# A change to a kernel

A Trainium2 kernel in Tile. Each change is traced through the code before it is run; then its result is given, and at the end why.

## The inputs

From the reference program:

~~~python
D_MODEL = 1024
BATCH = 1
SEQ = 256
DEPTH = 2
N_A = DEPTH // 2
N_B = DEPTH - N_A
MEM_LEN = 256
MEM_HEADS = 4
MEM_DH = D_MODEL // (2 * MEM_HEADS)
MEM_WIDTH = MEM_HEADS * MEM_DH
GLA_HEADS = 4
GLA_DV = D_MODEL // (2 * GLA_HEADS)
GLA_DK = GLA_DV // 2
GLA_QK = GLA_HEADS * GLA_DK
GLA_V = GLA_HEADS * GLA_DV
GLA_RANK = 16
GLA_TAU = 16.0
GLA_CHUNK = 64
NSA_HEADS = 8
NSA_GROUPS = 2
NSA_HPG = NSA_HEADS // NSA_GROUPS
NSA_DH = D_MODEL // (2 * NSA_HEADS)
NSA_WIDTH = NSA_HEADS * NSA_DH
KV_WIDTH = NSA_GROUPS * NSA_DH
CMP_BLOCK = 32
CMP_STRIDE = 16
CMP_HIDDEN = 256
SEL_BLOCK = 64
SEL_TOPN = 16
WINDOW = 512
Q_BLOCK = 128
FFN_DIM = ((8 * D_MODEL // 3 + 127) // 128) * 128
CONV_WIDTH = 3
EPS = 1e-6
A_PROJ = 2 * GLA_QK + 2 * GLA_V + GLA_RANK + MEM_WIDTH
B_PROJ = NSA_WIDTH + 3 * NSA_HEADS + MEM_WIDTH
SHARED_KV_PROJ = 6 * KV_WIDTH
F32 = jnp.float32
DEPTH_2 = 1
CHUNK = 64
N_META = 16
D_MIX = D_MODEL
D_ATTN = D_MIX // 2
HEAD_DIM = 64
D_POOL = D_MIX - D_ATTN
def setup_inputs(seed=0):
    out = dict(first_inputs(seed))
    for name, value in second_inputs(seed + 1).items():
        if name != "x":
            out[name + "_2"] = value
    return out
def setup_inputs(seed=0):
    import zlib
    import numpy as np
    out = dict(_drawn_inputs(seed))
    spreads = {}
    factors = {'g_mem': 8.0,
     'conv_b': 7.468,
     'a_b_alpha': 8.0,
     'a_g_head': 5.127,
     'g_kv': 8.0,
     'pe_k': 8.0,
     'pe_v': 2.681,
     'q_norm_w_2': 6.156,
     'k_norm_w_2': 8.0}
    for name, (base, spread) in spreads.items():
        noise = np.random.default_rng([zlib.crc32(name.encode()), seed]).standard_normal(out[name].shape)
        drawn = base * np.exp(spread * noise) if base else spread * noise
        out[name] = __import__('jax').numpy.asarray(drawn.astype(out[name].dtype))
    for name, factor in factors.items():
        out[name] = (out[name] * factor).astype(out[name].dtype)
    return out
~~~

## The kernel

This version passes the check below. Parts that the changes do not touch are left out, as marked.

~~~python
import numpy as np
import concourse.bass as bass
import concourse.tile as tile
from concourse import mybir
FT = mybir.dt.float32
FR = mybir.dt.float32r
I32 = mybir.dt.int32
U8 = mybir.dt.uint8
AF = mybir.ActivationFunctionType
OP = mybir.AluOpType
AX = mybir.AxisListType
PSUM = bass.MemoryType.PSUM
D, T, KD, META, LT, FF, NF = 1024, 256, 8, 16, 272, 2816, 22
EPS = 1e-6
NEG = -3.0e38
# ... lines 16 to 22 left out
def _std(name, l, c0):
    return _blk(name, l, [(c0, 128)])
def _half(name, l, c0):
    return [_blk(name, l, [(c0, 512)])]
def _down(name, l, m):
    return _blk(name, l, [(m * 128, 128)], 0, 22)
ALR = _blk("a_w_in", 0, [(1536, 16), (-1, 16)])
GLC = _blk("b_w_in", 0, [(512 + 3 * (4 * g + j) + c, 1) for c in range(3) for j in range(4) for g in range(2)]
           + [(-1, 8)])
FGC = _blk("w_in_2", 0, [(1536, 8), (-1, 24)])
def _bq(j):
    return _blk("b_w_in", 0, [(64 * j, 64), (64 * (4 + j), 64)])
VSW = _blk("w_kv", None, [(3 * 128, 128), (5 * 128, 128)])
def _consts():
    c = {}
# ... lines 38 to 44 stand in the diff
        j, t = i[:, None], i[None, :]
        same = j // (2 * s) == t // (2 * s)
        second = (t % (2 * s)) >= s
        mid = (t // (2 * s)) * 2 * s + s
        lv.append((same & np.where(second, (j >= mid) & (j <= t), (j > t) & (j < mid))).astype(np.float32))
        mk.append((same & (j < mid)).astype(np.float32)[:, np.flatnonzero(second[0])])
    mk.append(np.eye(128, dtype=np.float32))
    c["mlev"] = np.concatenate(lv, 1)
    c["mpre"] = (i[:, None] <= i[None, :]).astype(np.float32)
    c["gmask"] = np.concatenate(mk, 1)
    t, s = i[:, None] + 128, np.arange(256)[None, :]
    c["dist"] = np.where(t >= s, t - s, 3.0e38).astype(np.float32)
    bc = []
    for tt in range(2):
        t = i[:, None, None, None] + 128 * tt
        j, g, n = np.arange(4)[None, :, None, None], np.arange(2)[None, None, :, None], np.arange(16)[None, None, None, :]
        d = t - (16 * n + 31)
        slope = 2.0 ** -(4.0 * g + j + 1.0)
        bc.append(np.where((d >= 0) & (n < 15), -slope * d, NEG).astype(np.float32).reshape(128, 128))
    c["distc"] = np.concatenate(bc, 1)
    c["hmask"] = (i[:, None] // 16 == np.arange(8)[None, :]).astype(np.float32)
    r = np.zeros((128, 128), np.float32)
# ... lines 67 to 70 left out
    c["four"] = (i[:, None] % 32 == np.arange(32)[None, :]).astype(np.float32)
    r = np.zeros((128, 128), np.float32)
    r[:16] = np.tile(np.eye(16, dtype=np.float32), (1, 8))
# ... lines 74 to 79 left out
for _k, _v in CONST.items():
    COFF[_k] = (_o, _v.shape[1])
    _o += _v.shape[1]
NCONST = _o
VOFF, _o = {}, 0
for _k, _n in (("g_mix0", 8), ("g_mix1", 8), ("g_ffn0", 8), ("g_ffn1", 8), ("g_mem0", 8), ("g_mem1", 8), ("g_kv", 8),
               ("g_final", 8), ("norm1", 8), ("norm2", 8), ("conv_w0", 66), ("conv_w1", 66), ("conv_b0", 22),
               ("conv_b1", 22), ("g_head", 1), ("qn", 1), ("kn", 1), ("pool_scale", 4), ("b_fg", 1), ("pe_k", 16),
               ("pe_v", 16)):
    VOFF[_k] = (_o, _n)
    _o += _n
NVEC = _o
class Ev:
    def __init__(self):
        self.t = None
class Slots:
    def __init__(self, tiles):
        self.free = [(0.0, i, t) for i, t in enumerate(tiles)]
# ... lines 98 to 104 stand in the diff
LNEXP, EXPTANH, SILU = "natural_log_exp_and_others", "exp_and_others", "silu_and_others"
TABLES = {"Exp": (LNEXP, EXPTANH), "Ln": (LNEXP,), "Silu": (SILU,), "Tanh": (EXPTANH,)}
LOAD, TICK = 1.3, 3.4
HOP = {"P": 0.2, "V": 0.13, "S": 0.17, "G": 0.17, "D": 0.1}
class Sched:
    def __init__(self, nc):
        self.nc, self.exp_set = nc, LNEXP
        self.at = dict.fromkeys("PVSGD", 0.0)
        self.threads, self.now, self.hop, self.n, self.table, self.busy = [], 0.0, 0.0, 0, None, {}
    def spawn(self, gen, prio=5):
        th = Thread(gen, prio, self.now + self.hop, self.n)
        self.n += 1
        self.threads.append(th)
        self.threads.sort(key=lambda x: (x.prio, x.n))
        self._advance(th, None)
        return th.done
    def set(self, ev):
        ev.t = self.now + self.hop
    def give(self, slots, tile):
        slots.free.append((self.now + self.hop, self.n, tile))
        self.n += 1
    def _advance(self, th, value):
        keep = self.now, self.hop
        self.now, self.hop = th.t, HOP.get(th.eng, 0.0)
        try:
            th.item = th.gen.send(value)
            if LOG is not None and isinstance(th.item, Slots): th.why = "slot " + str(th.item.free[0][2] if th.item.free else th.item.n)[:40]
            elif LOG is not None and not isinstance(th.item, Op): th.why = "ev"
        except StopIteration:
            th.item = None
            th.done.t = th.t
            self.threads.remove(th)
        self.now, self.hop = keep
    def _settle(self):
        moved = True
        while moved:
            moved = False
            for th in list(self.threads):
                it = th.item
                if it is None or isinstance(it, Op):
                    continue
                if isinstance(it, Slots):
                    if it.free:
                        best = min(it.free, key=lambda f: f[:2])
                        it.free.remove(best)
                        if best[0] > th.t:
                            th.t, th.eng = best[0], None
                        self._advance(th, best[2])
                        moved = True
                    continue
                evs = [it] if isinstance(it, Ev) else it
                if all(e.t is not None for e in evs):
                    last = max([e.t for e in evs], default=0.0)
                    if last > th.t:
                        th.t, th.eng = last, None
                    self._advance(th, None)
                    moved = True
    def tables(self, name):
# ... lines 163 to 168 stand in the diff
            dur *= 2
        left = dur
        while left > 0:
            n = min(left, (tick + 1) * TICK - start)
            self.busy[tick] = self.busy.get(tick, 0.0) + n * share
            left, start, tick = left - n, start + n, tick + 1
        return dur
    def run(self):
        while True:
            self._settle()
            best = None
            for th in self.threads:
# ... lines 181 to 196 stand in the diff
            else: it.fn()
            dur = it.dur if it.eng != "P" else self.array(cost, it.dur, it.share)
            self.at[it.eng] = cost + dur
            th.t, th.eng = cost + dur + it.lat, it.eng
            self._advance(th, None)
def _n(ap):
    n = 1
    for s in ap.shape[1:]:
        n *= s
    return n
class Eng:
    def __init__(self, name, eng):
        self.name, self.eng = name, eng
    def __getattr__(self, op):
        f = getattr(self.eng, op)
        def make(out, *a, **k):
            n = _n(out)
            table = None
            if self.name == "S":
                if op == "activation":
                    func = str(a[1]).split(".")[-1]
                    table = func if func in TABLES else None
# ... lines 219 to 221 left out
            elif self.name == "V":
                if op == "tensor_reduce":
                    n = _n(a[0])
                e = 1.04e-3
                if op == "reciprocal":
# ... lines 227 to 232 left out
            return Op(self.name, d, lambda: f(out, *a, **k), table=table)
# ... lines 234 to 236 left out
        self.ev, self.uses, self.hi, self.lo = Ev(), 0, None, None
def _plan():
    s = _std
# ... lines 240 to 256 left out
def _chunks(plan):
    out, n, size = [], 0, 0
    for i, b in enumerate(plan):
        m = sum(c for _, c in b[2])
# ... lines 261 to 270 left out
def _second_order():
    s = _std
    p = [FGC]
    for i in range(4):
        p += [s("w_in_2", 0, 512 + 128 * i), s("w_in_2", 0, 128 * i)]
    p += [s("w_in_2", 0, 1544 + 128 * i) for i in range(4)]
    p += [s("w_in_2", 0, 1024 + 128 * i) for i in range(4)]
    return p
class Weights:
    def __init__(self, sch, plan, dram, dma, V, S, raw, hi, lo):
        self.sch, self.plan, self.dram, self.dma, self.V, self.S = sch, plan, dram, dma, V, S
        self.raw, self.hi, self.lo = raw, hi, lo
        self.chunks, tiles = [], [[] for _ in plan]
        for n, ts in _chunks(plan):
            parts = [Piece() for _ in range(0, n, PIECE)]
            for i, _, o, m in ts:
# ... lines 287 to 289 left out
        self.blocks = list(zip(plan, tiles))[::-1]
# ... lines 291 to 293 left out
    def _loads(self):
        off = 0
        for c, (n, parts, landed) in enumerate(self.chunks):
# ... lines 297 to 304 left out
    def _cuts(self):
        for c in range(len(self.chunks)):
            yield self.chunks[c][2]
            n, parts, _, raw = self.chunks[c]
            left = [len(parts)]
            for i, p in enumerate(parts):
                p.hi = yield self.hi
                o, m = i * PIECE, min(PIECE, n - i * PIECE)
                yield self.S.copy(p.hi[:, :m], raw[:, o:o + m])
                self.sch.spawn(self._rest(p, raw, o, m, left), 4)
    def _rest(self, p, raw, o, m, left):
        p.lo = yield self.lo
        yield self.V.tensor_sub(p.lo[:, :m], raw[:, o:o + m], p.hi[:, :m].bitcast(FT))
# ... lines 318 to 322 left out
        have, tiles = self.blocks.pop()
# ... lines 324 to 330 left out
class Set:
    def __init__(self, pair, n=KD, w=T):
        self.pair, self.hi, self.lo = pair, pair[0][:, :, :w], pair[1][:, :, :w]
        self.ev = [Ev() for _ in range(n)]
def body(tc, io):
    from contextlib import ExitStack
    nc = tc.nc
    sch = Sched(nc)
    V, S, G = Eng("V", nc.vector), Eng("S", nc.scalar), Eng("G", nc.gpsimd)
    P = nc.tensor
    spawn, give = sch.spawn, sch.give
# ... lines 342 to 344 left out
    def slots(pl, n, shape, name, dt=FT):
        return Slots([pl.tile(shape, dt, name=f"{name}{i}") for i in range(n)])
    def dma(dst, src, q=None):
        n = _n(dst) * 4.0 * dst.shape[0]
        return Op("D", 0.05 + n / 370e3, lambda: (q or nc.sync).dma_start(dst, src), lat=2.0)
    def mmcost(lhsT, rhs):
        n = _n(rhs)
        if lhsT.dtype == FR:
            return 0.000425 * n if n >= 256 else 0.213
        return 0.0017 * n if n >= 128 else 0.02 + 0.0008 * _n(lhsT) + 0.0008 * n
    def pe(*calls, side=1):
        def fn():
            for o, a, b, s, e in calls:
                r = P.matmul(o, a, b, start=s, stop=e)
            return r
        cost = [mmcost(a, b) for _, a, b, _, _ in calls]
        op = Op("P", sum(cost) / side, fn)
        op.share = sum(c * a.shape[0] * _n(a) for c, (_, a, _, _, _) in zip(cost, calls)) / 16384.0 / op.dur
        op.n = len(calls)
        return op
    def tr(*calls):
        def fn():
            for o, a, b in calls:
                r = P.transpose(o, a, b)
            return r
        op = Op("P", 0.11 * len(calls), fn)
        op.share = calls[0][1].shape[0] * _n(calls[0][1]) / 16384.0
        op.n = len(calls)
        return op
    base = pool("base")
    W = Weights(sch, _plan(), io["w"], dma, V, S, slots(base, 2, [128, CHUNK], "wraw"),
                slots(base, NP, [128, PIECE], "whi", FR), slots(base, NP, [128, PIECE], "wlo", FR))
    sets = Slots([(base.tile([128, KD, LT], FR, name=f"xh{i}"), base.tile([128, KD, LT], FR, name=f"xl{i}"))
                  for i in range(2)])
    heads = (base.tile([128, KD, T], FR, name="ch"), base.tile([128, KD, T], FR, name="cl"))
    x = base.tile([128, KD, T], FT, name="x")
    mem = base.tile([128, KD, T], FT, name="mem")
    meta = base.tile([128, KD, META], FT, name="meta")
    vec = base.tile([128, NVEC], FT, name="vec")
    cst = base.tile([128, NCONST], FT, name="cst")
    sqs = slots(base, 3, [128, LT], "sqt")
    sums = slots(base, 3, [128, T], "sum")
    norms = Slots([(base.tile([128, 2], FT, name=f"nt{i}"), base.tile([128, T], FT, name=f"nb{i}")) for i in range(3)])
    tiny = slots(base, 12, [128, 32], "tiny")
# ... lines 389 to 394 stand in the diff
    def v3(t, a, n=None):
        n = n or 512 // a
        return t[:, :a * n].rearrange("p (a b) -> p a b", a=a)
    def C(name):
        o, n = COFF[name]
        return cst[:, o:o + n]
    def vcol(name, i=0):
        o, n = VOFF[name]
        return vec[:, o + i:o + i + 1]
    def vcols(name):
        o, n = VOFF[name]
        return vec[:, o:o + n]
    ident, ones = C("ident"), C("ones")
    def dbg(name, ap):
        if DEBUG:
            d = nc.dram_tensor("dbg_" + name, tuple(ap.shape), FT, kind="ExternalOutput").ap()
            nc.gpsimd.dma_start(d, ap)
    def mm3(ps, blocks, st, cols=lambda a: a):
        n, k = sum(b[4] - b[3] for b in blocks), 0
        for b in blocks:
            for i, (p, o, m) in enumerate(W.get(b)):
                kk = b[3] + i
                yield p.ev, st.ev[kk]
                wh, wl = p.hi[:, o:o + m], p.lo[:, o:o + m]
                xh, xl = cols(st.hi[:, kk, :]), cols(st.lo[:, kk, :])
                yield pe((ps, wh, xh, k == 0, False), (ps, wh, xl, False, False), (ps, wl, xh, False, k == n - 1))
                W.used(p)
                k += 1
    def mm3_tok(pss, blocks, st):
        n, k = sum(b[4] - b[3] for b in blocks), 0
        for b in blocks:
            for i, (p, o, m) in enumerate(W.get(b)):
# ... lines 427 to 436 left out
    def evac(ev, bank, *ops):
        def th():
            for o in ops:
                yield o
            give(acc, bank)
            sch.set(ev)
        spawn(th(), 2)
    def proj(b, st, nm, out, ev, scale=None, n=T, rb=None):
        bank = yield acc
        ps = bank[:sum(c for _, c in b[2]), :n]
        yield from mm3(ps, [b], st)
        p = out.shape[0]
        def th():
            yield nm.ev
            r = (nm.rb if rb is None else rb)[:p, :]
            if scale is None:
                yield V.tensor_mul(out, ps[:p, :], r)
            else:
                yield V.scalar_tensor_tensor(out, ps[:p, :], scale, r, op0=OP.mult, op1=OP.mult)
            give(acc, bank)
            sch.set(ev)
        spawn(th(), 2)
    def proj_tok(blocks, st, nm, outs, ev):
        bk = []
        for _ in range(2):
            b = yield acc
            bk.append(b)
        n = outs[0].shape[1]
        yield from mm3_tok([b[:, :n] for b in bk], blocks, st)
        def th():
            yield nm.ev
            for tt in range(2):
                yield S.activation(outs[tt], bk[tt][:, :n], AF.Copy, scale=nm.rt[:, tt:tt + 1])
                give(acc, bk[tt])
            sch.set(ev)
        spawn(th(), 2)
    def split(src, hi, lo):
        yield S.copy(hi, src)
        yield V.tensor_sub(lo, src, hi.bitcast(FT))
    def scaled_split(src, g, hi, lo):
        yield S.activation(hi, src, AF.Copy, scale=g)
        yield V.scalar_tensor_tensor(lo, src, g, hi.bitcast(FT), op0=OP.mult, op1=OP.subtract)
    def set_tile(src, g, st, m, after=(), cuts=((0, T, 0),)):
# ... lines 480 to 485 left out
    def rsqrt(v, y, at):
        yield V.tensor_scalar(y.bitcast(I32), v.bitcast(I32), 1, None, op0=OP.logical_shift_right)
        yield V.tensor_scalar(y.bitcast(I32), y.bitcast(I32), -1.0, 1597463007.0, op0=OP.mult, op1=OP.add)
        for _ in range(3):
            yield V.scalar_tensor_tensor(at, y, -0.5, v, op0=OP.mult, op1=OP.mult)
            yield V.tensor_mul(at, at, y)
            yield V.scalar_tensor_tensor(y, at, 1.5, y, op0=OP.add, op1=OP.mult)
    class Sum:
        def __init__(self, sq, n=T):
            self.sq, self.n, self.ev = sq, n, [Ev() for _ in range(KD)]
        def add(self, src, m, after=(), **kw):
            def th():
                yield after
                if m == 0:
                    yield S.activation(self.sq, src, AF.Square, **kw)
                else:
                    t = yield sqs
                    yield S.activation(t[:, :self.n], src, AF.Square, **kw)
                    yield self.ev[m - 1]
                    yield G.tensor_add(self.sq, self.sq, t[:, :self.n])
                    give(sqs, t)
                sch.set(self.ev[m])
            spawn(th(), 3)
    def mean_tok(sq, ms):
        bank = yield att
        yield pe(*[(bank[:, tt:tt + 1], sq[:, tt * 128:tt * 128 + 128], ones[:, 0:1], True, True) for tt in range(2)])
        yield V.tensor_scalar(ms, bank[:, 0:2], 1.0 / D, EPS, op0=OP.mult, op1=OP.add)
        give(att, bank)
    def bcast_tok(rt, outs):
        dg = yield diag
        for tt in range(2):
            yield V.tensor_scalar(dg[:, tt, :], ident, rt[:, tt:tt + 1], None, op0=OP.mult)
        bank = yield att
        yield pe((bank[:, :256], ones, dg, True, True))
        give(diag, dg)
        for tt in range(2):
            yield S.copy(outs[tt], bank[:, tt * 128:tt * 128 + 128])
# ... lines 523 to 528 left out
    def norm_rows(nm, sm, sq_slot):
        def th():
            yield sm.ev[KD - 1], early_ev
            ms = yield tiny
            yield from mean_tok(sm.sq, ms[:, 0:2])
            if sq_slot is not None:
                give(sums, sq_slot)
            yield from rsqrt(ms[:, 0:2], nm.rt, ms[:, 2:4])
            give(tiny, ms)
# ... lines 538 to 540 left out
    def residual(m, bank, sm, outs, after=()):
        done = Ev()
        def th():
            yield after
            yield V.tensor_add(x[:, m, :], bank[:, :T], x[:, m, :])
            give(acc, bank)
# ... lines 547 to 549 left out
            for s, kw in sm:
                s.add(x[:, m, :], m, **kw)
# ... lines 552 to 567 left out
    def mem_attend(mq, mq_ev, kT, k_ev, v, v_ev, st, ps_, pts):
# ... lines 569 to 587 left out
        def head(h):
            pT = yield pts
            evs = [Ev(), Ev()]
# ... lines 591 to 603 left out
    def ffn(l, fs, nm, ready, after, second=False):
        with tc.tile_pool(name=f"ffn{l}", bufs=1, reuse_waits="tile") as pl:
# ... lines 606 to 662 left out
    def load(ev, dst, src, prio=1):
# ... lines 664 to 671 left out
    def main():
# ... lines 673 to 688 left out
        sch.exp_set = "natural_log_exp_and_others"
        with tc.tile_pool(name="gla", bufs=1, reuse_waits="tile") as pl:
            def t_(shape, name, dt=FT):
                return pl.tile(shape, dt, name=name)
# ... lines 693 to 746 left out
            at, ax = t_([128, 2, 2, 2, 128], "gat"), t_([128, 2, 2, 128], "gax")
# ... lines 748 to 790 left out
            def levels():
                yield V.memset(at, 0.0)
                for tt in range(2):
# ... lines 794 to 798 left out
                    for lv in range(8):
                        bk = [(yield att), (yield att)]
                        calls = []
# ... lines 802 to 828 left out
            def out_rows(tt):
# ... lines 830 to 835 left out
                calls = []
# ... lines 837 to 877 left out
            e0, e1 = (yield e_), (yield e_)
# ... lines 879 to 911 left out
        sch.exp_set = "exp_and_others"
        heads_b = Set(heads)
        with tc.tile_pool(name="nsa", bufs=1, reuse_waits="tile") as pl:
            def t_(shape, name, dt=FT):
                return pl.tile(shape, dt, name=name)
# ... lines 917 to 951 left out
            def compress():
# ... lines 953 to 1005 left out
                for tt in range(2):
                    bank = yield att
                    yield pe(*[(bank[:, j * 32:j * 32 + 32], q[:, j, tt * 128:tt * 128 + 128], kbd, True, True) for j in range(4)])
                    sc, mx = t_([128, 8, 16], f"csc{tt}"), t_([128, 8], f"cmx{tt}")
# ... lines 1010 to 1036 left out
            def gating():
# ... lines 1038 to 1042 left out
                yield S.activation(gates, pt[:, :, 0:24], AF.Exp, scale=-1.0)
                give(att, bank)
                yield V.tensor_scalar(gates, gates, 1.0, None, op0=OP.add)
                yield V.reciprocal(gates, gates)
                sch.set(gate_ev)
            spawn(gating(), 2)
            vsw, v_ev = t_([128, 2, 256], "vsw"), Ev()
# ... lines 1050 to 1052 left out
            biases, p_, pTs = slots(pl, 4, [128, T], "nbias"), slots(pl, 4, [128, 2, T], "np"), [slots(pl, 6, [128, 2 * n, 128], f"npT{n}") for n in (1, 2)]
            pv_ev = [Ev() for _ in range(4)]
            def chain(j, g, tt, bias, pT, out):
# ... lines 1056 to 1058 left out
                p, t = (yield p_), (yield tiny)
# ... lines 1060 to 1062 left out
                mx, sm_ = t[:, 0:2], t[:, 2:4]
                for b in range(2):
                    yield V.tensor_tensor_reduce(p[:, b, 0:n], sc[:, b, :], bias[:, 256 - n:], 1.0, -3.4e38,
                                                 OP.add, OP.max, mx[:, b:b + 1])
                give(att, bank)
                yield V.tensor_scalar(mx, mx, -1.0, None, op0=OP.mult)
                for b in range(2):
                    yield S.activation(p[:, b, 0:n], p[:, b, 0:n], AF.Exp, bias=mx[:, b:b + 1], accum_out=sm_[:, b:b + 1])
                yield V.tensor_scalar(sm_, sm_, 1.0e-30, None, op0=OP.max)
                yield V.reciprocal(sm_, sm_)
                yield gate_ev
                for b in range(2):
                    i = 8 * (b + 1) + 2 * j + g
                    yield V.tensor_scalar(p[:, b, 0:n], p[:, b, 0:n], sm_[:, b:b + 1], gates[:, tt, i:i + 1], op0=OP.mult, op1=OP.mult)
                give(tiny, t)
                bank = yield att
                pt = v3(bank, 2 * nk, 128)
                yield tr(*[(pt[:, b * nk + k, :], p[:, b, k * 128:k * 128 + 128], ident) for b in range(2) for k in range(nk)])
                give(p_, p)
                yield S.copy(pT[:, 0:2 * nk, :], pt)
                give(att, bank)
                sch.set(out)
            def heads_of(j):
# ... lines 1086 to 1088 left out
                bs, got, evs = [], {}, []
                for g in range(2):
                    b = yield biases
                    bs.append(b)
                    yield G.tensor_scalar(b, C("dist"), -2.0 ** -(4 * g + j + 1), None, op0=OP.mult)
                for tt in range(2):
                    for g in range(2):
                        got[g, tt] = yield pTs[tt]
                        evs.append(Ev())
                        spawn(chain(j, g, tt, bs[g], got[g, tt], evs[-1]), 3)
                yield evs
                for b in bs:
                    give(biases, b)
# ... lines 1102 to 1104 left out
                for tt in range(2):
                    nk, c = tt + 1, slice(tt * 128, tt * 128 + 128)
                    calls = [(po[g * 64:g * 64 + 64, c], vbd[:, 2 * j + g, :], pcT[:, c], True, False) for g in range(2)]
                    for b in range(2):
                        for k in range(nk):
                            for g in range(2):
                                calls.append((po[g * 64:g * 64 + 64, c], vsw[:, k, b * 128 + g * 64:b * 128 + g * 64 + 64],
                                              got[g, tt][:, b * nk + k, :], False, b == 1 and k == nk - 1))
                    yield pe(*calls, side=2)
                for (_, tt), t in got.items():
# ... lines 1115 to 1121 left out
            mq, mq_ev = t_([128, 4, T], "mq"), [Ev() for _ in range(4)]
            for h in range(4):
                yield from proj(_std("b_w_in", 0, 536 + 128 * h), qs, nm, mq[:, h, :], mq_ev[h], mqscale)
# ... lines 1125 to 1128 left out
            mk_ev, mv_ev = [Ev() for _ in range(4)], Ev()
            mem_attend(mq, mq_ev, mkT, mk_ev, mv, mv_ev, heads_b, slots(pl, 2, [128, T], "mp"), slots(pl, 2, [128, 2, T], "mpT"))
# ... lines 1131 to 1141 left out
        yield from out_half("b_w_out", 4, heads_b, lambda m, bank: residual(
            m, bank, ((sm, {}),), ((fs, vcol("g_ffn1", m), WHOLE),), (part[m],)))
# ... lines 1144 to 1148 left out
        def ready1():
            c["hs"], c["sq4"], c["sqh"] = Set((yield sets), w=LT), (yield sums), (yield sums)
            c["s4"], c["shh"] = Sum(c["sq4"]), Sum(c["sqh"])
            spawn(meta_rows(c["hs"]), 4)
        def meta_rows(hs):
            msq = yield tiny
            t = yield tiny
            for j in range(KD):
                yield S.activation(t[:, :META] if j else msq[:, :META], meta[:, j, :], AF.Square)
                if j:
                    yield V.tensor_add(msq[:, :META], msq[:, :META], t[:, :META])
                yield from scaled_split(meta[:, j, :], vcol("norm1", j), hs.hi[:, j, 128:144], hs.lo[:, j, 128:144])
            bank = yield att
            yield pe((bank[0:16, 0:1], msq[:, :META], ones[:, 0:1], True, True))
            yield V.tensor_scalar(t[0:16, 0:1], bank[0:16, 0:1], 1.0 / D, EPS, op0=OP.mult, op1=OP.add)
            yield from rsqrt(t[0:16, 0:1], t[0:16, 1:2], t[0:16, 2:3])
            yield V.tensor_scalar(msq[0:16, 0:16], ident[0:16, 0:16], t[0:16, 1:2], None, op0=OP.mult)
            yield pe((bank[:, 16:32], ones[0:16, :], msq[0:16, 0:16], True, True))
            yield S.copy(rb2[:, 128:144], bank[:, 16:32])
            give(att, bank)
            give(tiny, msq)
            give(tiny, t)
            sch.set(rm_ev)
        def after1(m, bank):
            residual(m, bank, ((c["s4"], {}), (c["shh"], {"scale": vcol("g_final", m)})),
                     ((c["hs"], gfn[:, m:m + 1], ((0, 128, 0), (128, 128, 144))),))
        yield from ffn(1, fs, nm, ready1, after1)
        hs, sq4, sqh, s4, shh = c["hs"], c["sq4"], c["sqh"], c["s4"], c["shh"]
# ... lines 1177 to 1180 left out
        nm2, nm4 = Norm(), Norm((yield norms))
        nm2.rb = rb2
        h_ev = Ev()
        def both_norms():
            yield s4.ev[KD - 1]
            a, b = (yield tiny), (yield tiny)
            yield from mean_tok(sq4, a[:, 0:2])
            give(sums, sq4)
            yield from rsqrt(a[:, 0:2], nm4.rt, a[:, 2:4])
            yield shh.ev[KD - 1]
            bank = yield att
            yield pe(*[(bank[:, tt:tt + 1], sqh[:, tt * 128:tt * 128 + 128], ones[:, 0:1], True, True) for tt in range(2)])
            give(sums, sqh)
            yield V.tensor_mul(b[:, 0:2], bank[:, 0:2], nm4.rt)
            give(att, bank)
            yield V.tensor_mul(b[:, 0:2], b[:, 0:2], nm4.rt)
            yield V.tensor_scalar(b[:, 0:2], b[:, 0:2], 1.0 / D, EPS, op0=OP.mult, op1=OP.add)
            yield from rsqrt(b[:, 0:2], a[:, 0:2], a[:, 2:4])
# ... lines 1199 to 1204 stand in the diff
            spawn(hidden(), 6)
        def hidden():
            yield from bcast_tok(nm4.rt, (nm4.rb[:, 0:128], nm4.rb[:, 128:256]))
            yield hs.ev
            for m in range(KD):
                yield V.scalar_tensor_tensor(x[:, m, :], x[:, m, :], vcol("g_final", m), nm4.rb, op0=OP.mult, op1=OP.mult)
            give(norms, nm4.pair)
            sch.set(h_ev)
        spawn(both_norms(), 1)
        if DEBUG:
            yield h_ev
            dbg("h", x)
        sch.exp_set = "natural_log_exp_and_others"
        heads_c = Set(heads)
        with tc.tile_pool(name="fox", bufs=1, reuse_waits="tile") as pl:
            def t_(shape, name, dt=FT):
                return pl.tile(shape, dt, name=name)
# ... lines 1222 to 1255 stand in the diff
                yield V.memset(one8, 1.0)
                yield f_ev
                yield S.activation(f1, f1, AF.Identity, bias=vec[0:8, VOFF["b_fg"][0]:VOFF["b_fg"][0] + 1])
                yield S.activation(f2, f1, AF.Abs)
                yield S.activation(f2, f2, AF.Exp, scale=-1.0)
                yield S.activation(f2, f2, AF.Ln, bias=1.0)
                yield V.scalar_tensor_tensor(f1, f1, 0.0, f2, op0=OP.min, op1=OP.subtract)
                init = 0.0
                for a, b in ((128, 144), (0, 128), (144, 272)):
                    yield V.tensor_tensor_scan(cum[:, a:b], one8[:, a:b], f1[:, a:b], init, OP.mult, OP.add)
                    init = cum[:, b - 1:b]
                bank = yield att
                pt = v3(bank, 2, 8)
                yield tr((pt[:, 0, :], cum[:, 0:128], ident[0:8, 0:8]), (pt[:, 1, :], cum[:, 144:272], ident[0:8, 0:8]))
                yield S.copy(cumt, pt)
                give(att, bank)
                sch.set(cum_ev)
            spawn(forget(), 2)
            biases = Slots([(pl.tile([128, 144], FT, name=f"fbias0_{i}"), pl.tile([128, LT], FT, name=f"fbias1_{i}")) for i in range(3)])
            p_ = slots(pl, 4, [128, LT], "fp")
            pms, pmT, pm_ev = [t_([128, 8, 16], f"pm{tt}") for tt in range(2)], t_([128, T], "pmT"), Ev()
            pT = {(h, tt): t_([128, tt + 1, 128], f"fpT{h}_{tt}") for h in range(8) for tt in range(2)}
            qn_ev, kn_ev = [Ev() for _ in range(4)], [Ev() for _ in range(4)]
            p_ev = {(h, tt): Ev() for h in range(8) for tt in range(2)}
            def head(h):
# ... lines 1281 to 1308 stand in the diff
                yield S.activation(p[:, 0:n], p[:, 0:n], AF.Exp, bias=mx, accum_out=sm_)
                yield V.reciprocal(sm_, sm_)
                yield V.tensor_scalar(p[:, 0:n], p[:, 0:n], sm_, None, op0=OP.mult)
                give(tiny, t)
                bank = yield att
                pt = v3(bank, tt + 1, 128)
                yield tr(*[(pt[:, i, :], p[:, a:a + 128], ident) for i, a in enumerate((0, 144)[:tt + 1])])
                yield G.tensor_copy(pms[tt][:, h, :], p[:, 128:144])
                give(p_, p)
                yield V.tensor_copy(pT[h, tt], pt)
                give(att, bank)
                sch.set(p_ev[h, tt])
# ... lines 1321 to 1340 stand in the diff
                yield list(p_ev.values())
                bank = yield att
                yield tr(*[(bank[:, tt * 128:tt * 128 + 128], pms[tt].rearrange("p a b -> p (a b)"), ident) for tt in range(2)])
                yield S.copy(pmT, bank[:, 0:256])
                give(att, bank)
                sch.set(pm_ev)
            spawn(meta_probs(), 3)
            us, ss = slots(pl, 2, [128, LT], "pu"), slots(pl, 2, [128, LT], "pss")
            pooled = slots(pl, 2, [128, T], "pooled")
            def pooling(g, bank):
                yield nm2.ev
                u = yield us
                for (a, b), o in (((128, 144), 0), ((0, 128), 16), ((144, 272), 144)):
                    yield V.tensor_mul(u[:, o:o + b - a], bank[:, a:b], rb2[:, a:b])
                give(acc, bank)
                s = u
                for i in range(g + 1):
                    d, o = 1 << i, (1 << (i + 1)) - 1
                    s2 = yield ss
                    yield G.tensor_add(s2[:, o:], s[:, o:], s[:, o - d:LT - d])
                    if s is not u:
# ... lines 1362 to 1364 left out
                yield V.scalar_tensor_tensor(pd, s[:, 16:], 1.0 / (2 << g), u[:, 16:], op0=OP.mult, op1=OP.subtract)
# ... lines 1366 to 1371 left out
                yield from scaled_split(bank[:, :T], vcol("pool_scale", g), heads_c.hi[:, 4 + g, :], heads_c.lo[:, 4 + g, :])
                give(att, bank)
                sch.set(heads_c.ev[4 + g])
            for g in range(4):
                bank = yield acc
                yield from mm3(bank[:, :LT], [_std("w_in_2", 0, 1544 + 128 * g)], hs)
                spawn(pooling(g, bank), 3)
            v, vm, vmb = t_([128, 2, 512], "fv"), t_([16, 512], "fvm"), t_([128, 8, 64], "vmb")
            vts, v_ev, vm_ev = slots(pl, 2, [128, LT], "vt"), [Ev() for _ in range(4)], Ev()
            def values(j, vt, ev):
# ... lines 1382 to 1384 left out
                yield tr(*[(pv[0:b - a, i, :], vt[:, a:b], ident) for i, (a, b) in enumerate(((0, 128), (144, 272), (128, 144)))])
                give(vts, vt)
                yield S.copy(v[:, :, j * 128:j * 128 + 128], pv[:, 0:2, :])
                yield S.copy(vm[:, j * 128:j * 128 + 128], pv[0:16, 2, :])
                give(att, bank)
                sch.set(v_ev[j])
            def meta_values():
                yield v_ev
                bank = yield att
                yield pe((bank, C("repm")[0:16, :], vm, True, True))
                yield V.tensor_mul(vmb, v3(bank, 8), C("hmask")[:, :, None].to_broadcast([128, 8, 64]))
                give(att, bank)
                sch.set(vm_ev)
            for j in range(4):
                e1 = Ev()
                vt = yield vts
                yield from proj(_std("w_in_2", 0, 1024 + 128 * j), hs, nm2, vt, e1, n=LT)
                spawn(values(j, vt, e1), 3)
            spawn(meta_values(), 3)
            give(sets, hs.pair)
            def mix(j):
# ... lines 1406 to 1409 left out
                calls = []
                for tt in range(2):
                    c = slice(tt * 128, tt * 128 + 128)
                    for i in range(tt + 2):
                        for e in range(2):
                            h = 2 * j + e
                            o = po[e * 64:e * 64 + 64, c]
                            if i <= tt:
                                calls.append((o, v[:, i, h * 64:h * 64 + 64], pT[h, tt][:, i, :], i == 0, False))
                            else:
                                calls.append((o, vmb[:, h, :], pmT[:, c], False, True))
                yield pe(*calls, side=2)
# ... lines 1422 to 1433 left out
        yield from out_half("w_out_2", 0, heads_c, lambda m, bank: residual(
            m, bank, ((sm, {}),), ((fs, vcol("norm2", m), WHOLE),), (part[m],)))
# ... lines 1436 to 1439 left out
        def last(m, bank):
            def th():
                y = yield sqs
                yield V.tensor_add(y[:, :T], bank[:, :T], x[:, m, :])
                give(acc, bank)
                yield dma(io["out"][m], y[:, :T], )
                give(sqs, y)
            spawn(th(), 1)
        yield from ffn(2, fs, nm, tuple, last, second=True)
# ... lines 1449 to 1451 left out
        end = sch.run()
# ... lines 1453 to 1457 left out
    return bass.AP(tensor=a.tensor, offset=a.offset, ap=[list(a.ap[0]), [144, 2], [1, 128]])
def _layout(inputs, plan):
    a = {k: np.asarray(v) for k, v in inputs.items()}
    def src(b):
        w = a[b[0]]
        return w if b[1] is None else w[b[1]]
    bo = a["b_w_out"]
    a["b_w_out"] = np.concatenate([bo[:, 0:512].reshape(-1, 2, 4, 64, D).transpose(0, 2, 1, 3, 4).reshape(-1, 512, D),
                                   bo[:, 512:]], 1)
    w = np.zeros(NW, np.float32)
    o = 0
    for n, tiles in _chunks(plan):
        view = w[o:o + 128 * n].reshape(128, n)
        for i, k, p, _ in tiles:
# ... lines 1472 to 1480 left out
    vec = np.zeros((128, NVEC), np.float32)
    def put(name, v):
        o, n = VOFF[name]
        vec[:v.shape[0], o:o + n] = v
# ... lines 1485 to 1495 left out
    put("qn", np.concatenate([a["q_norm_w_2"][0]] * 2)[:, None])
# ... lines 1497 to 1523 left out
def build():
    import concourse.bacc as bacc
    nc = bacc.Bacc("TRN2", target_bir_lowering=False, num_devices=1)
    io = {n: nc.dram_tensor(f"in_{n}_dram", s, FT, kind="ExternalInput").ap() for n, s in SHAPES.items()}
    io["out"] = nc.dram_tensor("out_0_dram", (KD, 128, T), FT, kind="ExternalOutput").ap()
    with tile.TileContext(nc, **TC) as tc:
        plan, _ = body(tc, io)
# ... lines 1531 to 1538 left out
~~~

## The check

Each version is built for the chip and then run in the instruction-level simulator with its race detector on. The run must end, and the outputs must be finite and agree with the reference within bounds. A version can fail by a data race, a semaphore race, a deadlock, NaN or inf, wrong values, a read of memory that it has not written, or a refusal by the build. The simulator fills memory that was never written with NaN and refuses most reads of bytes that still belong to an earlier tile. Tile gives a tile its slot at its first write; tiles of one tag take their slots in the order in which the code first writes them, while other ready work may be reordered; a deadlock over slots is found when the kernel is built.

## Change 1, to the kernel above

~~~diff
--- before.py
+++ after.py
@@ -38,7 +38,7 @@
     i = np.arange(128)
     c["ident"] = np.eye(128, dtype=np.float32)
     c["ones"] = np.ones((128, 128), np.float32)
-    c["blk"] = (i[:, None] // 64 == i[None, :] // 64).astype(np.float32)
+    c["half"] = (i[:, None] // 64 == np.arange(2)[None, :]).astype(np.float32)
     c["msuf"] = (i[:, None] > i[None, :]).astype(np.float32)
     lv, mk = [], []
     for s in (64, 32, 16, 8, 4, 2, 1):
@@ -98,7 +98,10 @@
         self.n = len(tiles)
 class Op:
     def __init__(self, eng, dur, fn, lat=0.0, table=None):
-        self.eng, self.dur, self.fn, self.lat, self.table = eng, dur, fn, lat, table
+        self.eng, self.dur, self.fn, self.lat, self.table, self.alt = eng, dur, fn, lat, table, None
+    def __or__(self, other):
+        self.alt = other
+        return self
 class Thread:
     def __init__(self, gen, prio, t, n):
         self.gen, self.prio, self.t, self.n, self.item, self.eng, self.done = gen, prio, t, n, None, None, Ev()
@@ -163,6 +166,10 @@
         self.table = name
         self.nc.scalar.preload_act_table_set(name)
         self.at["S"] += LOAD
+    def cost(self, th, op):
+        hop = 0.0 if th.eng is None or op.eng == th.eng in "PD" else HOP[th.eng]
+        load = LOAD if op.table and self.table not in TABLES[op.table] else 0.0
+        return max(self.at[op.eng], th.t + hop) + load
     def array(self, start, dur, share):
         tick = int(start / TICK)
         if self.busy.get(tick - 1, 0.0) < 0.37 * TICK:
@@ -181,16 +188,16 @@
                 it = th.item
                 if not isinstance(it, Op):
                     continue
-                hop = 0.0 if th.eng is None or it.eng == th.eng in "PD" else HOP[th.eng]
-                start = max(self.at[it.eng], th.t + hop)
-                cost = start + (LOAD if it.table and self.table not in TABLES[it.table] else 0.0)
+                cost = self.cost(th, it)
+                if it.alt is not None and self.cost(th, it.alt) + it.alt.dur < cost + it.dur:
+                    it = it.alt
+                    cost = self.cost(th, it)
                 if best is None or cost < best[0] - 1e-9:
-                    best = (cost, start, th)
+                    best = (cost, it, th)
             if best is None:
                 assert not self.threads, [(t.prio, t.gen.__name__, type(t.item)) for t in self.threads]
                 return max(self.at.values())
-            cost, start, th = best
-            it = th.item
+            cost, it, th = best
             if it.table and self.table not in TABLES[it.table]:
                 self.tables(self.exp_set if it.table == "Exp" else TABLES[it.table][0])
             if LOG is not None: old = self.at[it.eng]; r = it.fn(); LOG.append((it.eng, old, cost, it.dur, th.gen.__name__, getattr(th, "why", ""), th.gen.gi_frame.f_lineno, th.gen.gi_yieldfrom.gi_frame.f_lineno if th.gen.gi_yieldfrom is not None else 0, th.prio, getattr(it, 'n', 1), getattr(getattr(r, 'ins', r), 'name', None), id(th)))
@@ -389,6 +396,7 @@
     diag = slots(base, 1, [128, 2, 128], "dg")
     rb2 = base.tile([128, LT], FT, name="rb2")
     gfn = base.tile([128, KD], FT, name="gfn")
+    rco, rsq = base.tile([128, 10], FT, name="rco"), base.tile([128, 10], FT, name="rsq")
     banks = pool("banks", space=PSUM)
     acc = slots(banks, 4, [128, 512], "acc")
     att = slots(banks, 4, [128, 512], "att")
@@ -1199,6 +1207,18 @@
             yield V.tensor_mul(a[:, 0:2], a[:, 0:2], nm4.rt)
             yield rm_ev
             yield from bcast_tok(a[:, 0:2], (rb2[:, 0:128], rb2[:, 144:272]))
+            bank = yield att
+            yield pe((bank[:, 0:1], rb2[0:1, 16:144], ones[0:1, 0:1], True, True))
+            yield V.tensor_copy(a[:, 4:5], a[:, 1:2])
+            yield V.tensor_copy(a[:, 1:2], a[:, 0:1])
+            yield V.tensor_copy(a[:, 2:4], bank[:, 0:1].to_broadcast([128, 2]))
+            yield V.tensor_copy(a[:, 5:6], a[:, 4:5])
+            give(att, bank)
+            yield V.tensor_copy(rco[:, 0:6], a[:, 0:6])
+            yield V.tensor_copy(rco[:, 6:8], a[:, 0:2])
+            yield V.tensor_copy(rco[:, 8:10], a[:, 4:6])
+            yield V.scalar_tensor_tensor(rsq, rco, 1.0 / 64.0, rco, op0=OP.mult, op1=OP.mult)
+            yield V.tensor_scalar(rco[:, 6:10], rco[:, 6:10], -0.5, None, op0=OP.mult)
             sch.set(nm2.ev)
             give(tiny, a)
             give(tiny, b)
@@ -1222,34 +1242,52 @@
             sel, wpool, sel_ev, wp_ev = t_([8, 1024], "sel"), t_([128, 4, 128], "wpool"), Ev(), Ev()
             load(sel_ev, sel, io["sel"], 5)
             load(wp_ev, wpool, io["w_pool"], 5)
-            coef, coef_ev = t_([128, 2], "coef"), Ev()
+            coef, coef_ev = t_([128, 1], "coef"), Ev()
             q, k = t_([128, 4, T], "fq"), t_([128, 4, LT], "fk")
-            hn = [slots(pl, 2, [128, LT], f"hn_{n}") for n in "myz"]
+            hns, hnd = slots(pl, 2, [128, LT + T], "hns"), slots(pl, 2, [128, 24], "hnd")
+            rq, rqi = t_([128, 4, 2, 2], "rq"), t_([128, 4, 2, 2], "rqi")
             def coefs():
-                yield V.tensor_scalar(coef[:, 0:1], vcol("qn"), -0.0625, None, op0=OP.mult)
-                yield V.tensor_scalar(coef[:, 1:2], vcol("kn"), -0.5, None, op0=OP.mult)
+                yield V.scalar_tensor_tensor(coef, vcol("qn"), -0.0625, vcol("kn"), op0=OP.mult, op1=OP.mult)
                 sch.set(coef_ev)
             spawn(coefs(), 4)
-            def head_norm(buf, n, cf, ev, out):
-                yield ev, coef_ev
-                s = yield sqs
-                yield S.activation(s[:, :n], buf, AF.Square)
-                bank = yield att
-                yield pe((bank[:, :n], C("blk"), s[:, :n], True, True))
-                give(sqs, s)
-                mt, yt, zt = (yield hn[0]), (yield hn[1]), (yield hn[2])
-                mn, y, z = mt[:, :n], yt[:, :n], zt[:, :n]
-                yield V.tensor_scalar(mn, bank[:, :n], 1.0 / 64.0, EPS, op0=OP.mult, op1=OP.add)
-                give(att, bank)
-                yield S.activation(y, mn, AF.Ln)
+            def squares(bank, n, s, out, scale, ev):
+                if scale is None:
+                    yield S.copy(out, bank[:, :n]) | V.tensor_copy(out, bank[:, :n])
+                else:
+                    yield coef_ev
+                    yield S.activation(out, bank[:, :n], AF.Copy, scale=scale)
+                yield S.activation(s, bank[:, :n], AF.Square)
+                give(acc, bank)
+                sch.set(ev)
+            def head_norm(j, s, evs, q_out, k_out):
+                yield evs
+                d = yield hnd
+                v, y, z = d[:, 0:10], d[:, 10:20], d[:, 20:24]
+                bank = yield att
+                half = C("half")
+                yield pe(*[(bank[:, 2 * i:2 * i + 2], s[:, a:a + 128], half, True, True) for i, a in enumerate((0, 16, 144, LT, LT + 128))])
+                give(hns, s)
+                yield nm2.ev
+                yield V.tensor_mul(v, bank[:, 0:10], rsq)
+                give(att, bank)
+                yield V.tensor_scalar(v, v, EPS, None, op0=OP.add)
+                yield S.activation(y, v, AF.Ln)
                 yield S.activation(y, y, AF.Exp, scale=-0.5)
-                yield V.tensor_mul(z, y, y)
-                yield V.tensor_mul(z, z, mn)
-                yield V.scalar_tensor_tensor(z, z, 3.0, y, op0=OP.subtract, op1=OP.mult)
-                yield V.scalar_tensor_tensor(buf, buf, cf, z, op0=OP.mult, op1=OP.mult)
-                for sl, t in zip(hn, (mt, yt, zt)):
-                    give(sl, t)
-                sch.set(out)
+                yield V.tensor_mul(v, v, y)
+                yield V.tensor_mul(v, v, y)
+                yield V.scalar_tensor_tensor(y, v, 3.0, y, op0=OP.subtract, op1=OP.mult)
+                yield V.tensor_mul(y, y, rco)
+                rqj = rq[:, j].rearrange("p a b -> p (a b)")
+                bank = yield att
+                yield pe(*[(bank[:, o:o + n], y[:, 2 * i:2 * i + 2, None].to_broadcast([128, 2, 64]).rearrange("p a b -> p (a b)") if 0 else y[:, 2 * i:2 * i + 2, None].to_broadcast([128, 2, 64]), ident[:, a:a + n], True, True)
+                           for i, (o, a, n) in enumerate(((0, 0, 128), (128, 112, 16), (144, 0, 128)))])
+                yield V.tensor_copy(rqj, y[:, 6:10])
+                yield V.reciprocal(rqi[:, j].rearrange("p a b -> p (a b)"), rqj)
+                give(hnd, d)
+                sch.set(q_out)
+                yield V.tensor_mul(k[:, j, :], bank[:, :LT], k[:, j, :])
+                give(att, bank)
+                sch.set(k_out)
             f1, f2, cum, one8 = t_([8, LT], "f1"), t_([8, LT], "f2"), t_([8, LT], "cum"), t_([8, LT], "one8")
             cumt, f_ev, cum_ev = t_([128, 2, 8], "cumt"), Ev(), Ev()
             def forget():
@@ -1281,28 +1319,31 @@
                 j = h // 2
                 yield cum_ev, sel_ev
                 yield qn_ev[j], kn_ev[j]
-                both = yield biases
+                both, t = (yield biases), (yield tiny)
                 bank = yield att
                 yield pe((bank[:, :LT], sel[:, h * 128:h * 128 + 128], cum, True, True))
                 ends = []
                 for tt in range(2):
                     n = 144 if tt == 0 else LT
                     b = both[tt]
-                    yield S.activation(b[:, 0:n], bank[:, 0:n], AF.Identity, bias=cumt[:, tt, h:h + 1])
+                    ri = rqi[:, j, tt, h % 2:h % 2 + 1]
+                    yield V.tensor_mul(t[:, tt:tt + 1], cumt[:, tt, h:h + 1], ri)
+                    yield S.activation(b[:, 0:n], bank[:, 0:n], AF.Identity, scale=ri, bias=t[:, tt:tt + 1])
                     ends.append(Ev())
                     spawn(chain(h, tt, n, b, ends[tt]), 3)
                 give(att, bank)
+                give(tiny, t)
                 yield ends
                 give(biases, both)
             def chain(h, tt, n, b, end):
                 j, r, d0 = h // 2, slice((h % 2) * 64, (h % 2) * 64 + 64), 144 * tt
                 yield G.affine_select(b[:, d0:d0 + 128], b[:, d0:d0 + 128], pattern=[[-1, 128]], compare_op=OP.is_ge,
-                                      fill=NEG, base=0, channel_multiplier=1)
+                                      fill=-1.0e30, base=0, channel_multiplier=1)
                 p, t = (yield p_), (yield tiny)
                 bank = yield att
                 yield pe((bank[:, :n], q[r, j, tt * 128:tt * 128 + 128], k[r, j, 0:n], True, True))
                 mx, sm_ = t[:, 0:1], t[:, 1:2]
-                yield V.tensor_tensor_reduce(p[:, 0:n], bank[:, :n], b[:, 0:n], 1.0, -3.4e38, OP.add, OP.max, mx)
+                yield V.tensor_tensor_reduce(p[:, 0:n], bank[:, :n], b[:, 0:n], rq[:, j, tt, h % 2:h % 2 + 1], -3.4e38, OP.add, OP.max, mx)
                 give(att, bank)
                 sch.set(end)
                 yield V.tensor_scalar(mx, mx, -1.0, None, op0=OP.mult)
@@ -1321,20 +1362,15 @@
             order = _second_order()
             yield from proj(order[0], hs, nm2, f1, f_ev, n=LT)
             for j in range(4):
-                e1, e2 = Ev(), Ev()
-                yield from proj(_std("w_in_2", 0, 512 + 128 * j), hs, nm2, k[:, j, :], e1, n=LT)
-                spawn(head_norm(k[:, j, :], LT, coef[:, 1:2], e1, kn_ev[j]), 3)
+                evs = [Ev(), Ev()]
+                sj = yield hns
+                bank = yield acc
+                yield from mm3(bank[:, :LT], [_std("w_in_2", 0, 512 + 128 * j)], hs)
+                spawn(squares(bank, LT, sj[:, :LT], k[:, j, :], coef, evs[0]), 2)
                 bank = yield acc
                 yield from mm3(v3(bank, 2, 128), [_std("w_in_2", 0, 128 * j)], hs, strided)
-                def qev(j=j, bank=bank, e2=e2):
-                    yield nm2.ev
-                    for tt in range(2):
-                        yield V.tensor_mul(q[:, j, tt * 128:tt * 128 + 128], bank[:, tt * 128:tt * 128 + 128],
-                                           rb2[:, 144 * tt:144 * tt + 128])
-                    give(acc, bank)
-                    sch.set(e2)
-                spawn(qev(), 2)
-                spawn(head_norm(q[:, j, :], T, coef[:, 0:1], e2, qn_ev[j]), 3)
+                spawn(squares(bank, T, sj[:, LT:], q[:, j, :], None, evs[1]), 2)
+                spawn(head_norm(j, sj, evs, qn_ev[j], kn_ev[j]), 3)
                 for h in (2 * j, 2 * j + 1):
                     spawn(head(h), 3)
             def meta_probs():
~~~

### Trace

1. Hunks in order.
   - Constant `blk` (128 columns) becomes `half` (2 columns).
   - `Op` gains `alt` and `__or__`. `Sched.cost` is factored out, and `run` may take the alternative.
   - `base` gains `rco` and `rsq`, each [128,10].
   - `both_norms` uses one more `att` bank and fills `rco`, `rsq` before `nm2.ev`.
   - `coef` becomes [128,1]. `hn` gives way to `hns` (2 × [128,528]) and `hnd` (2 × [128,24]). `rq`, `rqi` [128,4,2,2] are new.
   - `squares` and a new `head_norm` replace the old norm. `head` scales its bias by `rqi`, and `chain` passes `rq` as scale with fill -1.0e30.
   - The j loop is rewritten and `qev` goes.

2. Does the scheduler still account correctly? `S.copy(...) | V.tensor_copy(...)` binds before `yield`, so one Op with `alt` arrives. In `run`, `it = it.alt` and `cost` are both recomputed, and `best = (cost, it, th)` carries the chosen Op to `it.fn()`, so exactly one of the two is emitted. `cost` adds `load` exactly as the old line did, and every Op has `alt = None` by construction.

3. `half`: element (p,c) is 1 when p // 64 == c. Later offsets in `COFF` move with the width. Whether an unseen line still calls `C("blk")` is not printed; the only printed use is removed.

4. New lines in `both_norms`. At that point `a[:,0:2]` holds r for tokens 0-127 and 128-255. `rb2[:,0:128]` and `rb2[:,144:272]` were just written, and columns 128-143 come before `rm_ev`, which is awaited. The matmul `rb2[0:1, 16:144]` by `ones[0:1, 0:1]` has K=1, M=128, N=1, so `bank[p,0]` = rb2[16+p].
   - Copies in order: a4=a1, a1=a0, a2 and a3=bank, a5=a4. The old a1 is saved before it is overwritten.
   - Result: a0..a5 = r0,r0,rmid,rmid,r1,r1. `rco[:,6:8]` = r0,r0 and `rco[:,8:10]` = r1,r1, so all ten columns are written.
   - `rsq` = r²/64 is taken before columns 6-9 are multiplied by -0.5, which is the needed order.
   All of it precedes `sch.set(nm2.ev)`. `tiny` is 32 wide, so columns 4 and 5 exist.

5. Is `hns` fully written before it is read? `squares` for k writes `sj[:, :LT]` (0-271), and for q `sj[:, LT:]` (272-527, 256 columns). `head_norm` waits on both events. Its five matmuls take columns 0, 16, 144, 272 and 400, each 128 long; the last ends at 528. Outputs fill bank columns 0-9, each matmul with start and stop on disjoint columns, so clearing `has_written` over the bank loses no sum; the Trainium skill's PSUM page says `first_mm` clears bits, not data.

6. Which chunk matches which r?
   - Chunk 0 is k tokens 0-127, columns 0-1, r0.
   - Chunk 1 is layout 16-143, columns 2-3, rb2[16+p].
   - Chunk 2 is 144-271, columns 4-5, r1.
   - Chunks 3 and 4 are q for tt 0 and 1, columns 6-9, r0 and r1.
   Then v = sum·r²/64 + EPS, as the former mean over normalized values.

7. Signs and factors. y starts as v^-0.5, v becomes v·y², and (v-3)·y is about -2·v^-0.5.
   - k columns: times r gives -2·r·s. Since k already carries qn·kn·(-0.0625), k ends as raw·r·s·0.125·qn·kn.
   - q columns: times -0.5·r gives +r·s, stored in `rq`.
   The former product was q: -0.0625·-2 = 0.125 with qn, k: -0.5·-2 = 1 with kn. The total is equal, and `rq` is positive, so the maximum over a row keeps its sense.

8. Back to channel layout. The stationary operand is `y[:, 2i:2i+2, None].to_broadcast([128,2,64])`, so M = 128 with channel m reading column 2i + m//64. Rows select through `ident`:
   - i=0: bank 0-127, tokens 0-127.
   - i=1: bank 128-143, p = 112-127, layout 16+112 = 128 up to 143.
   - i=2: bank 144-271, layout 144-271.
   All 272 columns that `V.tensor_mul(k[:, j, :], bank[:, :LT], ...)` reads are written. Is a 3-D step-0 stationary operand legal? Dim 0 steps one partition and later dims are element steps, which the skill's SBUF page allows for compute engines. The dead `if 0` branch never evaluates the merge of a step-0 axis. The element count is 128, and `dg` is already passed to a matmul in 3-D, though as moving operand. Whether the builder takes it as stationary cannot be settled from the print.

9. `rq[:, j]` flattened is (tt, h%2), filled from y 6-9 in the order (tt0,h0),(tt0,h1),(tt1,h0),(tt1,h1). Reads use `rq[:, j, tt, h % 2:h % 2 + 1]`, which agrees. `rqi` is its reciprocal, and both are written before `sch.set(q_out)`, which `head` awaits through `qn_ev`.

10. Score formula. `b` = (bank + cumt)·ri, since `t` = cumt·ri and scale = ri; partition p is the query token of tt. With scale applied to the sum, (q·k + b)·rq = q·k·rq + bank + cumt, as before. The mask -1.0e30·rq stays finite in fp32: r·s would need to pass 3e8, while s is at most 1000 by EPS. The diagonal stays open, so `exp` of the masked entries is 0 and `sm_` is positive. The old -3.0e38 could have overflowed for rq above 1.13; the new fill removes that. The skill says a Vector scalar may be a [P,1] pointer. Only `bank` is PSUM. That `tensor_tensor_reduce` takes its scale this way, and applies it after the add, is not printed.

11. Slots. `head_norm` holds an `att` bank while waiting for `nm2.ev`. `hnd` has 2 slots, so at most 2 of 4 banks are held there; `both_norms`, `meta_rows` and `bcast_tok` take one at a time from the other two. `give(hns, s)` comes before the wait, so the main loop can block only on `hnd`, whose holders depend on `both_norms`, a separate thread. `squares` frees `acc` without `nm2.ev`, so it holds banks for less time than `qev`.
    `tiny`: up to 3 heads (`biases` has 3) plus up to 4 chains (`p_` has 4) stay under 12, beside two or so norm threads. `head` gives `t` without waiting on its chains, so no cycle forms.

12. Races. V copy and S Square on one `acc` bank, S and V reads of `bank`, in-place `k` and reused `tiny` are all tile accesses that get semaphores automatically. Space: `hn` was 6528 B per partition and `hns` 4224 B; `cst` falls by 504 B while `rco`, `rsq` add 80 B.

13. Weighing. No data, slot or value fault followed from the printed lines. The riskiest new access is the pointer scale in `tensor_tensor_reduce(... rq[:, j, tt, ...])`; its bytes are closed by `V.tensor_copy(rqj, y[:, 6:10])` before `q_out`. Legality of that scale and of the broadcast stationary operand is the residual risk, a build refusal. The forecast is a pass.

Verdict before the run: it passes the check (chance of passing: 77 in 100).

### Result

The version was refused by the build.

~~~text
AssertionError: matmul: the stationary operand (lhsT) lowers to [[24, 128], [1, 2], [0, 64]], which must be a [K, M] pattern with exactly one free dimension (got 3 dims including the partition dim); slice or rearrange lhsT so its free dims merge (the compiler back end: "RHS AP can only have one free dimension")
  line 1566, in build: plan, _ = body(tc, io)
  line 1488, in body: end = sch.run()
  line 204, in run: else: it.fn()
  line 365, in fn: r = P.matmul(o, a, b, start=s, stop=e)
~~~

## Trying a fix

Steps 8 and 13 left this legality open; the message settles it. The lowered `lhsT` is partition step 24, count 128 (a row of the `hnd` tile, 24 wide), then [1, 2] for two columns of `y` and [0, 64] for the broadcast. A step of 1 followed by a step of 0 cannot merge, and a stationary operand may have only one free dimension. The line is the second `pe` of `head_norm`; rearranging the view would not remove the zero step. The repair writes the six k columns of `y` out, 64 times each, so that each stationary slice is 128 adjacent columns. One separate tile of 384 columns does that while `hns` is still released before `nm2.ev`. No other changed matmul has a broadcast stationary operand.

~~~diff
--- before.py
+++ after.py
@@ -1246,4 +1246,5 @@
             q, k = t_([128, 4, T], "fq"), t_([128, 4, LT], "fk")
             hns, hnd = slots(pl, 2, [128, LT + T], "hns"), slots(pl, 2, [128, 24], "hnd")
+            hnx = slots(pl, 1, [128, 384], "hnx")
             rq, rqi = t_([128, 4, 2, 2], "rq"), t_([128, 4, 2, 2], "rqi")
             def coefs():
@@ -1279,7 +1280,10 @@
                 yield V.tensor_mul(y, y, rco)
                 rqj = rq[:, j].rearrange("p a b -> p (a b)")
-                bank = yield att
-                yield pe(*[(bank[:, o:o + n], y[:, 2 * i:2 * i + 2, None].to_broadcast([128, 2, 64]).rearrange("p a b -> p (a b)") if 0 else y[:, 2 * i:2 * i + 2, None].to_broadcast([128, 2, 64]), ident[:, a:a + n], True, True)
+                e = yield hnx
+                yield V.tensor_copy(v3(e, 6, 64), y[:, 0:6, None].to_broadcast([128, 6, 64]))
+                bank = yield att
+                yield pe(*[(bank[:, o:o + n], e[:, 128 * i:128 * i + 128], ident[:, a:a + n], True, True)
                            for i, (o, a, n) in enumerate(((0, 0, 128), (128, 112, 16), (144, 0, 128)))])
+                give(hnx, e)
                 yield V.tensor_copy(rqj, y[:, 6:10])
                 yield V.reciprocal(rqi[:, j].rearrange("p a b -> p (a b)"), rqj)
~~~

Each stationary slice is now [128, 128] with unit step, and channel m still reads column 2i + m//64. The tile adds 1536 bytes per partition, less than the 2304 saved from `hn` to `hns`, even with `hnd`, `rq` and `rqi` counted. A holder of `hnx` waits only for `att`, and no `att` holder waits for `hnx`. The pointer scale of `tensor_tensor_reduce` has yet to meet the builder and the comparison, and remains the main risk of a second fault. Chance of passing: 76 in 100.

The patched version passed the check.

The run confirms that the build accepts a plain unit-step stationary slice and that the pointer scale of `tensor_tensor_reduce` passes too; the patched version was not run on a chip. The patch cures the fault. One `hnx` slot makes the four `head_norm` threads take turns from the copy to the matmuls, and each issues one more Vector copy. Columns of `s` could hold the copy if `give(hns, s)` came later; that form was not run.

## Why change 1 failed

Two free dims with counts above 1 merge only if the outer step equals inner step times inner count; the broadcast's inner step makes that product 0. A valid M therefore does not help. The rule comes from the message, which quotes the compiler back end, and it is asserted while the kernel is being built. Before the change the only matmul of `head_norm` had `C("blk")` as its stationary operand, a plain slice of `cst` with a single free dim; the refused matmul is new.

On a chip. The build refuses this version, so no program exists and nothing reaches a chip.

The trace in hindsight. Step 8 reached the operand and then left it: it found that the shape "cannot be settled from the print", and step 13 kept it as residual risk under a forecast of a pass. Step 13 also called the pointer scale of `tensor_tensor_reduce` the riskiest new access, yet the patched version keeps that scale unchanged and passes. The rule that step 8 took from the SBUF page is about which partitions and elements an operand reaches; how many free dims a stationary operand may have is a separate rule, which the message gives, and meeting the first does not meet the second.

The comparison with `dg` proved nothing. `dg` is the moving operand, and its [128, 2, 128] is contiguous, so its free dims merge. The dead branch `.rearrange("p a b -> p (a b)") if 0 else` marked the same spot: a merge is written there and switched off.

Step 11 says the main loop "can block only on `hnd`". The printed loop yields `hns` and `acc` directly; `hnd` is taken in `head_norm` and can delay the loop only through `hns`. No fault follows from that.

To carry over. When a change gives a matmul a broadcast or 3-D stationary operand, write out its [step, count] pairs and check that all free dims merge into one. A correct element count, or a 3-D moving operand that happens to be contiguous, does not show this.
